# A change to a kernel

A Trainium2 kernel in raw Bass. Each change is traced through the code before it is run; then its result is given, and at the end why.

## The inputs

From the reference program:

~~~python
D_MODEL = 1024
BATCH = 1
SEQ = 256
DEPTH = 1
MEM_LEN = 256
POOL_WINDOWS = (2, 4, 8, 16)
N_POOL_GROUPS = 4
D_POOL = D_MODEL
POOL_GROUP = D_POOL // N_POOL_GROUPS
D_LRU = D_MODEL
N_LRU_HEADS = 4
LRU_BLOCK = D_LRU // N_LRU_HEADS
CONV_WIDTH = 4
RG_C = 8.0
N_XATTN_HEADS = 4
XATTN_HEAD_DIM = D_MODEL // N_XATTN_HEADS
N_EXPERTS = 32
TOP_K = 4
D_EXPERT = D_MODEL
SWIGLU_LIMIT = 7.0
SWIGLU_ALPHA = 1.702
EXPERT_BLOCK = 256
RMS_EPS = 1e-6
OFF_POOL = 0
OFF_LRU_X = OFF_POOL + D_POOL
OFF_LRU_Y = OFF_LRU_X + D_LRU
OFF_GATE_A = OFF_LRU_Y + D_LRU
OFF_GATE_B = OFF_GATE_A + D_MODEL
D_IN_TOTAL = OFF_GATE_B + D_MODEL
kernel_name = "hybrid_pool_rglru_xattn_moe"
~~~

The reference program's inputs, by name, type and shape:

~~~text
x: float32 [1, 256, 1024]
mem: float32 [1, 256, 1024]
norm_mix: float32 [1, 1024]
w_in: float32 [1, 1024, 5120]
w_pool_group: float32 [1, 4, 256, 256]
pool_scale: float32 [1, 1024]
w_pool_proj: float32 [1, 1024, 1024]
conv_w: float32 [1, 4, 1024]
conv_b: float32 [1, 1024]
lru_w_a: float32 [1, 4, 256, 256]
lru_b_a: float32 [1, 1024]
lru_w_x: float32 [1, 4, 256, 256]
lru_b_x: float32 [1, 1024]
lru_lambda: float32 [1, 1024]
w_lru_proj: float32 [1, 1024, 1024]
w_mix_out: float32 [1, 1024, 1024]
norm_xattn: float32 [1, 1024]
norm_mem: float32 [1, 1024]
w_q: float32 [1, 1024, 1024]
w_kv: float32 [1, 1024, 2048]
w_o: float32 [1, 1024, 1024]
norm_moe: float32 [1, 1024]
w_router: float32 [1, 1024, 32]
b_router: float32 [1, 32]
w_gate_up: float32 [1, 32, 1024, 2048]
b_gate_up: float32 [1, 32, 2048]
w_down: float32 [1, 32, 1024, 1024]
b_down: float32 [1, 32, 1024]
norm_final: float32 [1024]
~~~

## The kernel

This version passes the check below. Parts that the changes do not touch are left out, as marked.

~~~python
from contextlib import ExitStack
import concourse.bass as bass
from concourse import mybir
F32 = mybir.dt.float32
F32R = mybir.dt.float32r
BF16 = mybir.dt.bfloat16
I32 = mybir.dt.int32
U32 = mybir.dt.uint32
ALU = mybir.AluOpType
ACT = mybir.ActivationFunctionType
AX = mybir.AxisListType
P = 128
D = 1024
KT = D // P
T = 256
TT = T // P
HEADS = 4
HD = D // HEADS
WINDOWS = (2, 4, 8, 16)
PAD = max(WINDOWS)
CONV = 4
EPS = 1e-6
EXPERTS = 32
TOPK = 4
LIMIT = 7.0
ALPHA = 1.702
CHUNK = 2048
BANK = 512
SLOTS = 64
ROUNDS = T // SLOTS
GU_CHUNKS = KT
DN_CHUNKS = KT // 2
PER_EXPERT = GU_CHUNKS + DN_CHUNKS
RAW = 6
# ... lines 35 to 40 stand in the diff
NCOL = KT * (len(COLS) - 1 + CONV)
CONST = {}
_at = 0
for _name, _n in (("ident", P), ("fold", SLOTS), ("before", P), ("ones", P), ("iota", T), ("inv", len(WINDOWS) * PAD)):
# ... lines 45 to 47 left out
DENSE = {}
_at = 0
for _name, _n in (("k", 4), ("v", 4), ("lrux", 4), ("pool", 4), ("ra", 1), ("rx", 1), ("grp", 1), ("gelu", 4),
                  ("ga", 4), ("gb", 4), ("pp", 4), ("lp", 4), ("mix", 4), ("q", 4), ("o", 4)):
# ... lines 52 to 69 stand in the diff
    used, partial = [], 0
    names = list(DENSE)
    for i, name in enumerate(names):
        count = (DENSE[names[i + 1]] if i + 1 < len(names) else NDENSE) - DENSE[name]
        for j in range(count):
            if name in TOKEN_MAJOR and j < count - 1:
                partial += 1
                used.append(("chunk_used", partial))
            elif name in TOKEN_MAJOR or count == 1:
                used.append(("unit_done", UNIT[name] + 4))
# ... lines 80 to 85 stand in the diff
    sem = lambda name: ctx.enter_context(nc.semaphore(name))
# ... lines 87 to 103 stand in the diff
        rows = lambda s: s[:, 0:plain].rearrange("p (t d) -> p t d", d=D)
        padded = lambda s: s[:, 0:wide].rearrange("p (k t) -> p k t", t=PAD + T)
# ... lines 106 to 119 stand in the diff
        n16 = TT * D
        xpart = [v.rearrange("p (t d) -> p t d", d=D)
                 for v in (half[0][:, 0:n16], half[0][:, n16:2 * n16], half[1][:, 0:n16])]
        onehot = half[1][:, n16:n16 + TT * SLOTS].rearrange("p (t c) -> p t c", c=SLOTS)
        rest_rows = rows(s8)
        gated = s5[:, 0:2 * D]
        x32, h32 = (s6[:, i * D:(i + 1) * D].rearrange("p (k c) -> p k c", c=2 * SLOTS) for i in range(2))
        gate, up, sig, lin = (s8[:, BANK * i:BANK * (i + 1)].rearrange("p (k c) -> p k c", c=SLOTS) for i in range(4))
        dlow, drow = s7[0:SLOTS, 0:D], s7[0:SLOTS, D:2 * D]
# ... lines 129 to 135 stand in the diff
        def carve(n):
            at[0] += n
            assert at[0] <= 1000
# ... lines 139 to 142 left out
        logit, pick, rankp, gmat, rowid, roundid, tmp = (carve(TT * EXPERTS).rearrange("p (t e) -> p t e", e=EXPERTS)
# ... lines 144 to 149 left out
        idx8 = sb("idx8", [P, 8 * TT], U32)
        sloti = sb("sloti", [P, TOPK * TT], I32)
        pick16 = sb("pick16", [P, TT, EXPERTS], BF16)
        mat16 = sb("mat16", [P, 2, P], BF16)
# ... lines 154 to 170 stand in the diff
            return r * PER_ROUND + e * PER_EXPERT + (CHUNKS_0 - DN_CHUNKS + i)
        def place(i):
            return NDENSE - DN_CHUNKS + i
        def fills(r, e, i):
            return r * (PER_ROUND // RAW) + e * (PER_EXPERT // RAW) + (place(i) // RAW + 1)
        def needed_rounds(eng):
            eng.wait_ge(S["route_done"], 1)
            return eng.value_load(nround_i[0:1, 0:1], min_val=1, max_val=ROUNDS)
# ... lines 179 to 191 stand in the diff
                    .then_inc(loaded[place(i) % RAW], 16)
            def down_chunk(r, e, i, k):
                sp.wait_ge(S["chunk_used"], number(r, e, i) - (RAW - 1))
                rows2 = w_down[bass.ds((e - 1) * D + k * 2 * P, 2 * P), :]
                sp.dma_start(raw[:, place(i) % RAW, :].rearrange("p (f d) -> p f d", d=D),
                             rows2.rearrange("(f p) d -> p f d", p=P)).then_inc(loaded[place(i) % RAW], 16)
            for k in range(RAW):
                name, count = used[NDENSE - RAW + k]
                sp.wait_ge(S[name], count)
                sp.dma_start(raw[:, (NDENSE + k) % RAW, :], w_gate_up[k * P:(k + 1) * P, :])\
                    .then_inc(loaded[(NDENSE + k) % RAW], 16)
# ... lines 203 to 216 left out
            for t in range(TT):
                sp.wait_ge(S["result"], t + 1)
                sp.dma_start(out[t * P:(t + 1) * P, :], res[:, t, :]).then_inc(S["written"], 16)
# ... lines 220 to 230 stand in the diff
            with pool.Fori(0, n) as r:
                with pool.Fori(0, BLOCKS) as k:
                    done = r * BLOCKS + k + 1
# ... lines 234 to 237 left out
                    pool.sem_inc(S["drow_free"], 1)
# ... lines 239 to 243 left out
                    pool.wait_ge(gathered[j], (r + 1) * 16)
        @block.scalar
# ... lines 246 to 253 stand in the diff
                                         accum_out=ssum[:, 2 * n + t:2 * n + t + 1]).then_inc(S["squared"], 1)
                act.wait_ge(S["squared"], 2 * n + 2)
                nc.scalar.activation(root[:, 2 * n:2 * n + 2], ssum[:, 2 * n:2 * n + 2], ACT.Sqrt,
                                     scale=1.0 / D, bias=EPS).then_inc(S["rooted"], 1)
            def units(name, n, fn):
                for j in range(n):
                    u = UNIT[name] + j
# ... lines 261 to 277 stand in the diff
                        ins = nc.scalar.activation(dst[:, k, :], b[:, (k % 2) * T:(k % 2 + 1) * T], ACT.Sigmoid,
                                                   bias=p_(bias, k))
                        ins.then_inc(S["freed_act"] if k % 2 else S["act_seq"], 1)
                return fn
            units("ra", 4, logistic_gate(r_f, "lru_b_a"))
            act.wait_ge(S["pool_done"], 1)
# ... lines 284 to 308 stand in the diff
                    ins = nc.scalar.activation(prob[:, j, q, :], b[:, q * T:(q + 1) * T], ACT.Exp, scale=HD ** -0.5,
                                               bias=snegm[:, 2 * j + q:2 * j + q + 1],
                                               accum_out=ssm[:, 2 * j + q:2 * j + q + 1])
                    ins.then_inc(S["freed_act"] if q else S["act_seq"], 1)
# ... lines 313 to 318 stand in the diff
            nc.scalar.activation(xpart[0], xn_rows, ACT.Copy).then_inc(S["part_hi"], 1)
            for n in (1, 2):
                act.wait_ge(S["part_rest"], n)
                nc.scalar.activation(xpart[n], rest_rows, ACT.Copy).then_inc(S["part_hi"], 1)
            act.wait_ge(S["gate_in"], 1)
            for t in range(TT):
                nc.scalar.activation(gates[:, TOPK * t:TOPK * (t + 1)], top8[:, 8 * t:8 * t + TOPK], ACT.Exp,
                                     bias=negtop[:, t:t + 1], accum_out=gsum[:, t:t + 1]).then_inc(S["gate_exp"], 1)
            act.preload_act_table(ACT.Sigmoid)
            def split(r, e, i):
                act.wait_ge(loaded[place(i) % RAW], fills(r, e, i) * 16)
                act.wait_ge(S["chunk_used"], number(r, e, i) - (SPL - 1))
                nc.scalar.activation(whi[:, place(i) % SPL, :], raw[:, place(i) % RAW, 0:SPLIT], ACT.Copy)\
                    .then_inc(S["whi_ready"], 1)
            def x_high(r, e):
                act.wait_ge(S["x_ready"], r * BLOCKS + e + 1)
                nc.scalar.activation(xpair[:, :, 0:SLOTS], x32[:, :, 0:SLOTS], ACT.Copy).then_inc(S["xhi_ready"], 1)
# ... lines 336 to 345 left out
            def gate_sigmoid(count):
                act.wait_ge(S["gate_ready"], count)
# ... lines 348 to 389 left out
        def _(dve):
# ... lines 391 to 396 left out
            def units(name, n, fn):
                for j in range(n):
                    u = UNIT[name] + j
                    dve.wait_ge(S["unit_done"], u + 1)
                    fn(j, ps[:, u % 8, :])
            two = lambda b: b.rearrange("p (k t) -> p k t", t=T)
# ... lines 403 to 408 left out
            def gained(dst, gain):
                def fn(j, b):
                    V.tensor_scalar(dst[:, 2 * j, :], b[:, 0:T], p_(gain, 2 * j), None, ALU.mult)\
                        .then_inc(S["dve_seq"], 1)
                    seq[0] += 1
                    V.tensor_scalar(dst[:, 2 * j + 1, :], b[:, T:2 * T], p_(gain, 2 * j + 1), None, ALU.mult)\
                        .then_inc(S["freed_dve"], 1)
# ... lines 416 to 422 stand in the diff
            V.memset(u_pool[:, :, 0:PAD], 0.0).then_inc(S["pads_zero"], 1)
            V.tensor_copy(mat16[:, :, :], cst[:, CONST["before"][0]:CONST["ones"][1]].rearrange(
# ... lines 425 to 430 stand in the diff
            link(V.reciprocal(lam_s, lam_s))
            link(V.tensor_tensor(lam_s, lam_s, lam_y, ALU.mult))
            link(V.tensor_tensor(lam_z, lam_s, lam_s, ALU.mult))
            link(V.tensor_scalar(lam_p, lam_z, 1.0 / 19, None, ALU.mult))
            for odd in range(17, 1, -2):
                link(V.scalar_tensor_tensor(lam_p, lam_p, 1.0 / odd, lam_z, ALU.add, ALU.mult))
# ... lines 437 to 445 stand in the diff
            dve.wait_ge(S["freed_dve"], evacuated(UNIT["lrux"] + 3)[1])
            for tap in range(CONV):
                shift = PAD - (CONV - 1) + tap
# ... lines 449 to 464 left out
            dve.wait_ge(S["freed_act"], evacuated(UNIT["pool"] + 3)[1])
# ... lines 466 to 470 left out
            for g, w in enumerate(WINDOWS):
                src = (win_a, win_b)[g % 2]
# ... lines 473 to 477 left out
            dve.sem_inc(S["pool_done"], 1)
            def scaled(j, b):
                for k in (2 * j, 2 * j + 1):
                    V.tensor_scalar(pool_f[:, k, :], b[:, (k % 2) * T:(k % 2 + 1) * T], p_("pool_scale", k), None,
                                    ALU.mult).then_inc(S["freed_dve"] if k % 2 else S["dve_seq"], 1)
# ... lines 483 to 487 left out
            V.tensor_scalar(b_f, b_f, 0.0, None, ALU.min).then_inc(S["inner_done"], 1)
            dve.wait_ge(S["freed_act"], evacuated(UNIT["rx"] + 3)[1])
            dve.wait_ge(S["mult_done"], 1)
# ... lines 491 to 496 left out
            dve.wait_ge(S["freed_act"], evacuated(UNIT["gelu"] + 3)[1])
            link(V.tensor_tensor(gtmp_f, gelu_f, gelu_f, ALU.mult))
            link(V.tensor_scalar(gtmp_f, gtmp_f, 0.044715, 1.0, ALU.mult, ALU.add))
            V.tensor_tensor(gtmp_f, gtmp_f, gelu_f, ALU.mult).then_inc(S["gelu_arg"], 1)
            dve.wait_ge(S["scan_done"], KT)
# ... lines 502 to 511 stand in the diff
                dve.wait_ge(S["freed_dve"], evacuated(UNIT["lp"] + j)[1])
# ... lines 513 to 524 stand in the diff
                V.tensor_scalar(snegm[:, 2 * j:2 * j + 2], smax[:, 2 * j:2 * j + 2], -(HD ** -0.5), None, ALU.mult)\
                    .then_inc(S["rowmax"], 1)
            units("score", 4, maxima)
            for j in range(HEADS):
                dve.wait_ge(S["freed_act"], evacuated(UNIT["score"] + j)[1])
                dve.wait_ge(S["act_seq"], 8 + j + 1)
                link(V.reciprocal(srec[:, 2 * j:2 * j + 2], ssm[:, 2 * j:2 * j + 2]))
# ... lines 532 to 538 stand in the diff
            for n in range(2):
                dve.wait_ge(S["part_hi"], n + 1)
                V.tensor_tensor(rest_rows, (xn_rows, rest_rows)[n], xpart[n], ALU.subtract)\
                    .then_inc(S["part_rest"], 1)
            dve.wait_ge(S["in_router"], 48)
            u = UNIT["logit"]
            dve.wait_ge(S["unit_done"], u + 1)
            bias = router_b.unsqueeze(1).broadcast_to([P, TT, EXPERTS])
# ... lines 547 to 553 stand in the diff
                link(V.max_index(idx8[:, 8 * t:8 * t + 8], top8[:, 8 * t:8 * t + 8], logit[:, t, :]))
                link(V.tensor_scalar(negtop[:, t:t + 1], tops(top8, t, 0), -1.0, None, ALU.mult))
            dve.sem_inc(S["gate_in"], 1)
# ... lines 557 to 563 left out
            V.tensor_copy(pick16[:], pick).then_inc(S["picked"], 1)
            dve.wait_ge(S["gate_exp"], TT)
            link(V.reciprocal(grec, gsum))
            for t in range(TT):
                mine = gates[:, TOPK * t:TOPK * (t + 1)]
# ... lines 569 to 575 left out
            dve.sem_inc(S["gmat_done"], 1)
            u = UNIT["rank"]
            dve.wait_ge(S["unit_done"], u + 1)
            got = ps[:, u % 8, 0:3 * EXPERTS].rearrange("p (t e) -> p t e", e=EXPERTS)
            link(V.tensor_copy(rankp, got[:, 0:TT, :]))
            V.tensor_reduce(cntmax, got[:, TT, :], AX.X, ALU.max).then_inc(S["freed_dve"], 1)
            dve.wait_ge(S["freed_dve"], evacuated(u)[1])
# ... lines 583 to 589 left out
            dve.sem_inc(S["route_done"], 1)
# ... lines 591 to 605 left out
            dve.wait_ge(S["unit_done"], u + 1)
            V.tensor_copy(gT[:], ps[0:EXPERTS, u % 8, 0:T]).then_inc(S["freed_dve"], 1)
            units("bd", 4, onto_residual)
            def split(r, e, i):
                dve.wait_ge(S["whi_ready"], number(r, e, i) - (CHUNKS_0 - 1))
                V.tensor_tensor(wlo[:, place(i) % SPL, :], raw[:, place(i) % RAW, 0:SPLIT],
                                whi[:, place(i) % SPL, :].bitcast(F32), ALU.subtract).then_inc(S["wlo_ready"], 1)
# ... lines 613 to 617 left out
            gain = col[:, COL["norm_moe"]:COL["norm_moe"] + KT].unsqueeze(2).broadcast_to([P, KT, SLOTS])
            def x_whole(r, e):
                dve.wait_ge(S["sel_done"], r * BLOCKS + e + 1)
                V.tensor_tensor(x32[:, :, 0:SLOTS], ps[:, 6, :].rearrange("p (k c) -> p k c", c=SLOTS), gain,
                                ALU.mult).then_inc(S["x_ready"], 1)
            def x_low(r, e):
# ... lines 624 to 629 stand in the diff
                    b = bgu_sb[:, bass.ds(e, 1), KT * n:KT * (n + 1)].rearrange("p o k -> p (o k)").unsqueeze(2)
                    V.tensor_tensor(dst, ps[:, 6 + n, :].rearrange("p (k c) -> p k c", c=SLOTS),
                                    b.broadcast_to([P, KT, SLOTS]), ALU.add).then_inc(S[name], 1)
                dve.wait_ge(S["gate_biased"], count)
                V.tensor_scalar(gate, gate, LIMIT, None, ALU.min).then_inc(S["gate_ready"], 1)
            def swiglu(count):
                dve.wait_ge(S["up_biased"], count)
                V.tensor_scalar(up, up, LIMIT, -LIMIT, ALU.min, ALU.max).then_inc(S["up_ready"], 1)
                dve.wait_ge(S["up_ready"], count)
                dve.wait_ge(S["gate_ready"], count)
                V.scalar_tensor_tensor(lin, up, 1.0, gate, ALU.add, ALU.mult).then_inc(S["lin_ready"], 1)
                dve.wait_ge(S["lin_ready"], count)
                dve.wait_ge(S["sig_ready"], count)
                V.tensor_tensor(h32[:, :, 0:SLOTS], sig, lin, ALU.mult).then_inc(S["h_ready"], 1)
            def h_low(count):
                dve.wait_ge(S["hhi_ready"], count)
                V.tensor_tensor(hpair[:, :, SLOTS:], h32[:, :, 0:SLOTS], hpair[:, :, 0:SLOTS].bitcast(F32),
                                ALU.subtract).then_inc(S["hlo_ready"], 1)
# ... lines 648 to 654 left out
            dve.sem_inc(S["drow_ready"], 1)
# ... lines 656 to 707 left out
            dve.sem_inc(S["fin_sum"], 1)
            dve.wait_ge(S["in_fin"], 16)
# ... lines 710 to 715 left out
        def _(pe):
            def begin(u):
                if u >= 8:
                    eng, count = evacuated(u - 8)
                    pe.wait_ge(freed[eng], count)
                return ps[:, u % 8, :]
            def chunk(name, j):
                n = DENSE[name] + j
                pe.wait_ge(loaded[n % RAW], 16 * (n // RAW + 1))
                return raw[:, n % RAW, :]
            def transposed(name, src):
                for j in range(KT // 2):
                    b = begin(UNIT[name] + j)
                    for k in (2 * j, 2 * j + 1):
                        for t in range(TT):
# ... lines 731 to 757 stand in the diff
                w = chunk(name, 0).rearrange("p (h k n) -> p h k n", h=HEADS, k=2)
                for h in range(HEADS):
                    b = begin(UNIT[name] + h)
                    for n in range(2):
                        for k in range(2):
# ... lines 763 to 796 stand in the diff
                for q in range(TT):
                    for k in range(2):
                        last = nc.tensor.matmul(b[:, q * T:(q + 1) * T], q_f[:, 2 * h + k, q * P:(q + 1) * P],
                                                k_f[:, 2 * h + k, :], start=k == 0, stop=k == 1)
                last.then_inc(S["unit_done"], 1)
            for h in range(HEADS):
                pe.wait_ge(S["prob_done"], TT * (h + 1))
                b = begin(UNIT["pT"] + h)
                for m in range(TT):
                    for q in range(TT):
                        at = m * T + q * P
                        last = nc.tensor.transpose(b[:, at:at + P], prob[:, h, q, m * P:(m + 1) * P], ident)
                last.then_inc(S["unit_done"], 1)
            for h in range(HEADS):
                pe.wait_ge(S["freed_act"], evacuated(UNIT["pT"] + h)[1])
                b = begin(UNIT["oT"] + h)
                for n in range(2):
                    for m in range(TT):
                        at = h * HD + n * P
# ... lines 816 to 823 stand in the diff
            pe.wait_ge(S["freed_dve"], evacuated(UNIT["xnT"] + 3)[1])
            b = begin(UNIT["logit"])
            for t in range(TT):
                for k in range(KT):
                    last = nc.tensor.matmul(b[:, t * EXPERTS:(t + 1) * EXPERTS], xn_f[:, k, t * P:(t + 1) * P],
                                            router_w[:, k, :], start=k == 0, stop=k == KT - 1)
            last.then_inc(S["unit_done"], 1)
            pe.wait_ge(S["picked"], 1)
            b = begin(UNIT["rank"])
            lower, whole = mat16[:, 0, :], mat16[:, 1, :]
            for n, terms in enumerate((((lower, 0),), ((whole, 0), (lower, 1)), ((whole, 0), (whole, 1)))):
                for i, (m, t) in enumerate(terms):
                    last = nc.tensor.matmul(b[:, n * EXPERTS:(n + 1) * EXPERTS], m, pick16[:, t, :], start=i == 0,
                                            stop=i == len(terms) - 1)
            last.then_inc(S["unit_done"], 1)
            pe.wait_ge(S["gmat_done"], 1)
            b = begin(UNIT["gT"])
            for t in range(TT):
                last = nc.tensor.transpose(b[0:EXPERTS, t * P:(t + 1) * P], gmat[:, t, :], ident)
            last.then_inc(S["unit_done"], 1)
            pe.wait_ge(S["freed_dve"], evacuated(UNIT["gT"])[1])
            for i in range(4):
                b = begin(UNIT["bd"] + i)
                t, h = i // 2, i % 2
                nc.tensor.matmul(b, gT[:, t * P:(t + 1) * P], bdown_sb[:, h * BANK:(h + 1) * BANK], start=True,
                                 stop=True).then_inc(S["unit_done"], 1)
            def chunk_products(r, e, i, pair, whole32, tiles, bank, opens, closes):
                n = number(r, e, i) - CHUNKS_0
                pe.wait_ge(loaded[place(i) % RAW], fills(r, e, i) * 16)
                pe.wait_ge(S["whi_ready"], n + 1)
                pe.wait_ge(S["wlo_ready"], n + 1)
                for b in range(4):
# ... lines 856 to 858 left out
                    if b < 3:
                        cut = slice(b * BANK, (b + 1) * BANK)
# ... lines 861 to 871 left out
            def select(r, e):
                pe.wait_ge(S["onehot_ready"], (r * BLOCKS + e + 1) * TT)
                for k in range(KT):
                    for n in range(3):
                        for t in range(TT):
                            last = nc.tensor.matmul(ps[:, 6, k * SLOTS:(k + 1) * SLOTS],
# ... lines 878 to 890 left out
            def turn(r, e):
                pe.wait_ge(S["gated_out"], (r * EXPERTS + e) * 4 + 8)
                pe.wait_ge(S["x_ready"], r * BLOCKS + e + 2)
                for j in range(2 * KT):
                    last = nc.tensor.matmul(ps[:, 6 + j // KT, (j % KT) * SLOTS:(j % KT + 1) * SLOTS],
# ... lines 896 to 970 left out
~~~

## The check

Each version is built for the chip and then run in the instruction-level simulator with its race detector on. The run must end, and the outputs must be finite and agree with the reference within bounds. A version can fail by a data race, a semaphore race, a deadlock, NaN or inf, wrong values, a read of memory that it has not written, or a refusal by the build. The simulator fills memory that was never written with NaN and refuses most reads of bytes that still belong to an earlier tile.

## Change 1, to the kernel above

~~~diff
--- before.py
+++ after.py
@@ -35,6 +35,7 @@
 SPL = 4
 BLOCKS = EXPERTS + 1
 SPLIT = 3 * BANK
+DSPL = SPL * SPLIT // CHUNK
 COLS = ["norm_mix", "norm_mem", "norm_xattn", "norm_moe", "pool_scale", "conv_b", "lru_b_a", "lru_b_x",
         "lru_lambda", "conv_w"]
 COL = {name: KT * i for i, name in enumerate(COLS)}
@@ -52,18 +53,27 @@
     DENSE[_name] = _at
     _at += _n
 NDENSE = _at
+PER_HEAD = ("ra", "rx", "grp")
+SPLIT_CHUNKS = [n for n in range(NDENSE) if n not in [DENSE[name] for name in PER_HEAD]]
+OPERANDS = ("mem", "h", "pool", "lru", "merged", "xn", "attn")
 UNIT, EVAC = {}, []
-for _name, _n, _eng in (("memT", 4, "dve"), ("k", 4, "dve"), ("v", 4, "act"), ("xT", 4, "dve"), ("lrux", 4, "dve"),
+for _name, _n, _eng in (("memT", 4, "lo"), ("k", 4, "dve"), ("v", 4, "act"), ("xT", 4, "lo"), ("lrux", 4, "dve"),
                         ("pool", 4, "act"), ("ra", 4, "act"), ("rx", 4, "act"), ("grp", 4, "dve"),
                         ("gelu", 4, "act"), ("ga", 4, "act"), ("gb", 4, "act"), ("pp", 4, "dve"), ("lp", 4, "dve"),
-                        ("mix", 4, "dve"), ("x1T", 4, "dve"), ("q", 4, "dve"), ("score", 4, "act"), ("pT", 4, "act"),
-                        ("oT", 4, "dve"), ("o", 4, "dve"), ("xnT", 4, "dve"), ("logit", 1, "dve"), ("rank", 1, "dve"),
+                        ("mix", 4, "dve"), ("x1T", 4, "lo"), ("q", 4, "dve"), ("score", 4, "act"), ("pT", 4, "act"),
+                        ("oT", 4, "lo"), ("o", 4, "dve"), ("xnT", 4, "dve"), ("logit", 1, "dve"), ("rank", 1, "dve"),
                         ("gT", 1, "dve"), ("bd", 4, "dve")):
     UNIT[_name] = len(EVAC)
     EVAC += [_eng] * _n
 NUNIT = len(EVAC)
 def evacuated(unit):
+    if EVAC[unit] == "lo":
+        for name, operand in (("memT", "mem"), ("xT", "h"), ("x1T", "xn"), ("oT", "attn")):
+            if 0 <= unit - UNIT[name] < 4:
+                return "lo", split_tiles(operand, 2 * (unit - UNIT[name]) + 1)
     return EVAC[unit], EVAC[: unit + 1].count(EVAC[unit])
+def split_tiles(operand, k):
+    return KT * OPERANDS.index(operand) + k + 1
 TOKEN_MAJOR = ("v", "mix", "o")
 CHUNKS_0 = len(TOKEN_MAJOR) * (KT // 2 - 1)
 def dense_used():
@@ -80,6 +90,7 @@
             else:
                 used.append(("unit_done", UNIT[name] + j + 1))
     return used
+USED = dense_used()
 def build(nc, x, mem, cols, consts, dense, bgu, b_router, w_router, norm_final, w_gate_up, w_down, b_down, out):
     ctx = ExitStack()
     sb = lambda name, shape, dt=F32: ctx.enter_context(nc.sbuf_tensor(name, shape, dt))
@@ -87,17 +98,22 @@
     with ctx:
         scratch = nc.dram_tensor("expert_rows", (BLOCKS * SLOTS, D), F32, kind="Internal").ap()
         raw = sb("raw", [P, RAW, CHUNK])
-        whi = sb("whi", [P, SPL, SPLIT], F32R)
-        wlo = sb("wlo", [P, SPL, SPLIT], F32R)
-        xpair = sb("xpair", [P, KT, 2 * SLOTS], F32R)
-        hpair = sb("hpair", [P, KT, 2 * SLOTS], F32R)
+        whi_all = sb("whi", [P, SPL * SPLIT], F32R)
+        wlo_all = sb("wlo", [P, SPL * SPLIT], F32R)
+        whi, wlo = (w[:, :].rearrange("p (s c) -> p s c", c=SPLIT) for w in (whi_all, wlo_all))
+        dense_hi, dense_lo = (w[:, :].rearrange("p (s c) -> p s c", c=CHUNK) for w in (whi_all, wlo_all))
+        act_hi_all = sb("act_hi", [P, KT * T], F32R)
+        act_lo_all = sb("act_lo", [P, KT * T], F32R)
+        act_hi, act_lo = (a[:, :].rearrange("p (k t) -> p k t", t=T) for a in (act_hi_all, act_lo_all))
+        pair = lambda i: act_lo_all[:, i * D:(i + 1) * D].rearrange("p (k c) -> p k c", c=2 * SLOTS)
+        xpair, hpair = pair(0), pair(1)
         res = sb("res", [P, TT, D])
         cst = sb("cst", [P, NCONST])
         col = sb("col", [P, NCOL])
         bgu_sb = sb("bgu_sb", [P, EXPERTS, 2 * KT])
         wide = KT * (PAD + T)
         plain = KT * T
-        s0, s2, s3, s4, s7, s8, s9 = (sb(f"s{i}", [P, plain]) for i in (0, 2, 3, 4, 7, 8, 9))
+        s0, s2, s3, s7, s8, s9 = (sb(f"s{i}", [P, plain]) for i in (0, 2, 3, 7, 8, 9))
         s1, s5, s6 = (sb(f"s{i}", [P, wide]) for i in (1, 5, 6))
         ps = ctx.enter_context(nc.psum_tensor("ps", [P, 8, BANK], F32))
         feat = lambda s: s[:, 0:plain].rearrange("p (k t) -> p k t", t=T)
@@ -106,14 +122,15 @@
         c_ = lambda name: cst[:, CONST[name][0]:CONST[name][1]]
         p_ = lambda name, k: col[:, COL[name] + k:COL[name] + k + 1]
         ident, fold, iota = c_("ident"), c_("fold"), c_("iota")
-        mem_rows, mem_f, k_f, v_rows = rows(s0), feat(s1), feat(s2), rows(s3)
-        xs_rows, h_f = rows(s7), feat(s4)
+        mem_rows, k_f, v_rows = rows(s0), feat(s2), rows(s3)
+        xs_rows = rows(s7)
         u_lru, xr_f = padded(s1), feat(s0)
         u_pool, win_a, win_b, pool_f = padded(s5), padded(s1), padded(s6), feat(s7)
         r_f, i_f, a_f, b_f = feat(s8), feat(s6), feat(s1), feat(s5)
         hs_f, gelu_f, gtmp_f = feat(s8), feat(s9), feat(s0)
         siga_f, sigb_f, m_f = feat(s6), feat(s1), feat(s5)
-        xn_rows, xn_f, q_f, o_f = rows(s0), feat(s4), feat(s6), feat(s8)
+        xn_rows, q_f = rows(s0), feat(s6)
+        xn_f = feat(s8)
         prob = s1[:, 0:plain].rearrange("p (h q m) -> p h q m", h=HEADS, q=TT)
         probT = s5[:, 0:plain].rearrange("p (h m q) -> p h m q", h=HEADS, m=TT)
         half = [s[:, :].bitcast(BF16) for s in (s2, s3)]
@@ -129,7 +146,7 @@
         router_w = s9[:, 0:KT * EXPERTS].rearrange("p (k e) -> p k e", e=EXPERTS)
         router_b = s9[:, KT * EXPERTS:(KT + 1) * EXPERTS]
         bdown_sb = s9[0:EXPERTS, BANK:BANK + D]
-        fin_g = s4[:, 0:D]
+        fin_g = s9[:, 0:D]
         gather = [s[:, D * i:D * (i + 1)] for s in (s0, s1, s5, s8) for i in range(2)]
         router = sb("router", [P, 1000])
         at = [0]
@@ -154,17 +171,18 @@
         nround_i = sb("nround_i", [P, 1], I32)
         gT = sb("gT", [EXPERTS, T])
         loaded = [sem(f"loaded{i}") for i in range(RAW)]
-        names = """in_x in_mem in_cst in_router in_fin
+        names = """in_x in_mem in_cst in_bgu in_router in_fin
+            dense_hi_ready dense_lo_ready hi_done lo_done
             chunk_used unit_done freed_dve freed_act squared rooted normed dve_seq act_seq
             lam_abs lam_exp pads_zero xr_done pool_done decay_done inner_done mult_done scan_done
-            gelu_arg gelu_sig yb_done m_done rowmax prob_done part_hi part_rest
-            gate_in gate_exp picked gmat_done logits_read route_done
+            gelu_arg gelu_sig yb_done m_done lam_done rowmax prob_done part_hi part_rest
+            gate_in gate_exp picked gmat_done  route_done
             onehot_ready sel_done x_ready xhi_ready xlo_ready whi_ready wlo_ready gated_out turned
             gate_biased up_biased gate_ready up_ready lin_ready sig_ready h_ready hhi_ready hlo_ready
             dlow_out drow_ready stored drow_free weighed summed fin_sum fin_sq fin_root fin_rec result written""".split()
         S = {n: sem(n) for n in names}
         gathered = [sem(f"gathered{i}") for i in range(TT * TOPK)]
-        freed = {"dve": S["freed_dve"], "act": S["freed_act"]}
+        freed = {"dve": S["freed_dve"], "act": S["freed_act"], "lo": S["lo_done"]}
         block = ctx.enter_context(nc.Block())
         PER_ROUND = PER_EXPERT * EXPERTS
         def number(r, e, i):
@@ -179,13 +197,14 @@
         @block.sync
         def _(sp):
             sp.dma_start(mem_rows, mem.rearrange("(t p) d -> p t d", p=P)).then_inc(S["in_mem"], 16)
-            sp.dma_start(res[:], x.rearrange("(t p) d -> p t d", p=P)).then_inc(S["in_x"], 16)
-            used = dense_used()
+            used = USED
             for n in range(NDENSE):
                 if n >= RAW:
                     name, count = used[n - RAW]
                     sp.wait_ge(S[name], count)
                 sp.dma_start(raw[:, n % RAW, :], dense[n]).then_inc(loaded[n % RAW], 16)
+                if n == 1:
+                    sp.dma_start(res[:], x.rearrange("(t p) d -> p t d", p=P)).then_inc(S["in_x"], 16)
             def gate_up_chunk(r, e, i, k):
                 sp.wait_ge(S["chunk_used"], number(r, e, i) - (RAW - 1))
                 sp.dma_start(raw[:, place(i) % RAW, :], w_gate_up[bass.ds(e * D + k * P, P), :])\
@@ -220,11 +239,17 @@
             sp.wait_ge(S["written"], 16 * TT)
         @block.gpsimd
         def _(pool):
+            pool.dma_start(bgu_sb[:], bgu).then_inc(S["in_bgu"], 16)
+            for m, n in enumerate(SPLIT_CHUNKS):
+                pool.wait_ge(S["dense_hi_ready"], m + 1)
+                nc.gpsimd.tensor_tensor(dense_lo[:, m % DSPL, :], raw[:, n % RAW, :],
+                                        dense_hi[:, m % DSPL, :].bitcast(F32), ALU.subtract)\
+                    .then_inc(S["dense_lo_ready"], 1)
             pool.wait_ge(S["yb_done"], 1)
             pool.dma_start(router_w, w_router.rearrange("(k p) e -> p k e", p=P)).then_inc(S["in_router"], 16)
             pool.dma_start(router_b, b_router).then_inc(S["in_router"], 16)
             pool.dma_start(bdown_sb, b_down).then_inc(S["in_router"], 16)
-            pool.wait_ge(S["logits_read"], 1)
+            pool.wait_ge(S["freed_dve"], evacuated(NUNIT - 1)[1])
             pool.dma_start(fin_g, norm_final).then_inc(S["in_fin"], 16)
             pool.sem_inc(S["drow_free"], 1)
             n = needed_rounds(pool)
@@ -246,8 +271,6 @@
         def _(act):
             act.dma_start(cst[:], consts).then_inc(S["in_cst"], 16)
             act.dma_start(col[:], cols).then_inc(S["in_cst"], 16)
-            act.dma_start(bgu_sb[:], bgu).then_inc(S["in_cst"], 16)
-            act.wait_ge(S["in_cst"], 48)
             def squares(n, src, junk):
                 for t in range(TT):
                     nc.scalar.activation(junk[:, t, :], src[:, t, :], ACT.Square,
@@ -261,17 +284,57 @@
                     act.wait_ge(S["unit_done"], u + 1)
                     fn(j, ps[:, u % 8, :])
             two = lambda b: b.rearrange("p (k t) -> p k t", t=T)
+            next_split = [0]
+            def weights_after(name, j):
+                while next_split[0] < len(SPLIT_CHUNKS):
+                    m = next_split[0]
+                    if m >= DSPL:
+                        if SPLIT_CHUNKS[m - DSPL] > DENSE[name] + j:
+                            break
+                        who, count = USED[SPLIT_CHUNKS[m - DSPL]]
+                        act.wait_ge(S[who], count)
+                    elif m > j + DSPL:
+                        break
+                    n = SPLIT_CHUNKS[m]
+                    act.wait_ge(loaded[n % RAW], 16 * (n // RAW + 1))
+                    nc.scalar.activation(dense_hi[:, m % DSPL, :], raw[:, n % RAW, :], ACT.Copy)\
+                        .then_inc(S["dense_hi_ready"], 1)
+                    next_split[0] += 1
+            def high_from_psum(name, gain):
+                def fn(j, b):
+                    for k in (2 * j, 2 * j + 1):
+                        nc.scalar.activation(act_hi[:, k, :], b[:, (k % 2) * T:(k % 2 + 1) * T], ACT.Copy,
+                                             scale=p_(gain, k) if gain else 1.0).then_inc(S["hi_done"], 1)
+                units(name, 4, fn)
+            def high_of(src, j):
+                nc.scalar.activation(act_hi[:, 2 * j:2 * j + 2, :], src[:, 2 * j:2 * j + 2, :], ACT.Copy)\
+                    .then_inc(S["hi_done"], 2)
+            def evacuate(name, j, fn):
+                u = UNIT[name] + j
+                act.wait_ge(S["unit_done"], u + 1)
+                fn(j, ps[:, u % 8, :])
             act.wait_ge(S["in_mem"], 16)
-            squares(0, mem_rows, rows(s4))
+            squares(0, mem_rows, rows(s9))
+            weights_after("k", -3)
+            act.wait_ge(S["in_cst"], 32)
+            high_from_psum("memT", "norm_mem")
+            weights_after("k", 0)
             act.wait_ge(S["in_x"], 16)
             squares(1, res, xs_rows)
             act.wait_ge(S["lam_abs"], 1)
             nc.scalar.activation(lam_y, lam_mag, ACT.Exp, scale=-1.0).then_inc(S["lam_exp"], 1)
+            weights_after("k", 3)
+            weights_after("v", 2)
             units("v", 4, lambda j, b: nc.scalar.activation(
                 v_rows[:, j // 2, (j % 2) * BANK:(j % 2 + 1) * BANK], b, ACT.Copy).then_inc(S["freed_act"], 1))
+            high_from_psum("xT", "norm_mix")
+            weights_after("v", 3)
+            weights_after("lrux", 3)
             act.wait_ge(S["pads_zero"], 1)
-            units("pool", 4, lambda j, b: nc.scalar.activation(
-                u_pool[:, 2 * j:2 * j + 2, PAD:], two(b), ACT.Copy).then_inc(S["freed_act"], 1))
+            for j in range(4):
+                evacuate("pool", j, lambda j, b: nc.scalar.activation(
+                    u_pool[:, 2 * j:2 * j + 2, PAD:], two(b), ACT.Copy).then_inc(S["freed_act"], 1))
+                weights_after("pool", j)
             def logistic_gate(dst, bias):
                 def fn(j, b):
                     for k in (2 * j, 2 * j + 1):
@@ -284,25 +347,55 @@
             units("rx", 4, logistic_gate(i_f, "lru_b_x"))
             act.wait_ge(S["freed_act"], evacuated(UNIT["ra"] + 3)[1])
             act.wait_ge(S["act_seq"], 8)
+            act.wait_ge(S["lam_done"], 1)
             for k in range(KT):
                 nc.scalar.activation(a_f[:, k, :], r_f[:, k, :], ACT.Exp, scale=lam_c[:, k:k + 1])\
                     .then_inc(S["decay_done"], 1)
                 nc.scalar.activation(b_f[:, k, :], r_f[:, k, :], ACT.Tanh, scale=lam_c[:, k:k + 1])\
                     .then_inc(S["decay_done"], 1)
-            units("gelu", 4, lambda j, b: nc.scalar.activation(
-                gelu_f[:, 2 * j:2 * j + 2, :], two(b), ACT.Copy).then_inc(S["freed_act"], 1))
-            act.wait_ge(S["inner_done"], 1)
-            nc.scalar.activation(b_f, b_f, ACT.Sqrt, scale=-1.0).then_inc(S["mult_done"], 1)
+            for j in range(4):
+                evacuate("gelu", j, lambda j, b: nc.scalar.activation(
+                    gelu_f[:, 2 * j:2 * j + 2, :], two(b), ACT.Copy).then_inc(S["freed_act"], 1))
+                weights_after("gelu", j)
+                if j == 1:
+                    act.wait_ge(S["inner_done"], 1)
+                    nc.scalar.activation(b_f, b_f, ACT.Sqrt, scale=-1.0).then_inc(S["mult_done"], 1)
             act.wait_ge(S["scan_done"], KT)
-            units("ga", 4, lambda j, b: nc.scalar.activation(
-                siga_f[:, 2 * j:2 * j + 2, :], two(b), ACT.Sigmoid).then_inc(S["freed_act"], 1))
-            act.wait_ge(S["gelu_arg"], 1)
-            nc.scalar.activation(gtmp_f, gtmp_f, ACT.Sigmoid, scale=2.0 * 0.7978845608028654)\
-                .then_inc(S["gelu_sig"], 1)
-            units("gb", 4, lambda j, b: nc.scalar.activation(
-                sigb_f[:, 2 * j:2 * j + 2, :], two(b), ACT.Sigmoid).then_inc(S["freed_act"], 1))
+            for j in range(4):
+                evacuate("ga", j, lambda j, b: nc.scalar.activation(
+                    siga_f[:, 2 * j:2 * j + 2, :], two(b), ACT.Sigmoid).then_inc(S["freed_act"], 1))
+                weights_after("ga", j)
+                if j == 1:
+                    act.wait_ge(S["gelu_arg"], 1)
+                    nc.scalar.activation(gtmp_f, gtmp_f, ACT.Sigmoid, scale=2.0 * 0.7978845608028654)\
+                        .then_inc(S["gelu_sig"], 1)
+            act.wait_ge(S["freed_dve"], evacuated(UNIT["grp"] + 3)[1])
+            for j in range(4):
+                if j == 3:
+                    act.wait_ge(S["unit_done"], UNIT["gb"] + 4)
+                    for i in range(4):
+                        high_of(pool_f, i)
+                evacuate("gb", j, lambda j, b: nc.scalar.activation(
+                    sigb_f[:, 2 * j:2 * j + 2, :], two(b), ACT.Sigmoid).then_inc(S["freed_act"], 1))
+                weights_after("gb", j)
+            weights_after("pp", 2)
+            act.wait_ge(S["yb_done"], 1)
+            act.wait_ge(S["unit_done"], UNIT["pp"] + 4)
+            for j in range(4):
+                high_of(hs_f, j)
+            weights_after("pp", 3)
+            weights_after("lp", 2)
+            act.wait_ge(S["unit_done"], UNIT["lp"] + 4)
+            for j in range(4):
+                act.wait_ge(S["m_done"], j + 1)
+                high_of(m_f, j)
+            weights_after("lp", 3)
+            weights_after("mix", 2)
             act.wait_ge(S["freed_dve"], evacuated(UNIT["mix"] + 3)[1])
             squares(2, res, xn_rows)
+            weights_after("mix", 3)
+            high_from_psum("x1T", "norm_xattn")
+            weights_after("q", 3)
             def exps(j, b):
                 act.wait_ge(S["rowmax"], j + 1)
                 for q in range(TT):
@@ -313,6 +406,8 @@
             units("score", 4, exps)
             units("pT", 4, lambda j, b: nc.scalar.activation(
                 probT[:, j, :, :], b.rearrange("p (m q) -> p m q", q=T), ACT.Copy).then_inc(S["freed_act"], 1))
+            high_from_psum("oT", None)
+            weights_after("o", 3)
             act.wait_ge(S["freed_dve"], evacuated(UNIT["o"] + 3)[1])
             squares(3, res, xn_rows)
             act.wait_ge(S["normed"], 8)
@@ -416,7 +511,19 @@
                 return fn
             def copied(dst):
                 return lambda j, b: V.tensor_copy(dst[:, 2 * j:2 * j + 2, :], two(b)).then_inc(S["freed_dve"], 1)
-            dve.wait_ge(S["in_cst"], 48)
+            def low_from_psum(name, operand, gain):
+                def fn(j, b):
+                    for k in (2 * j, 2 * j + 1):
+                        dve.wait_ge(S["hi_done"], split_tiles(operand, k))
+                        V.scalar_tensor_tensor(act_lo[:, k, :], b[:, (k % 2) * T:(k % 2 + 1) * T],
+                                               p_(gain, k) if gain else 1.0, act_hi[:, k, :].bitcast(F32), ALU.mult,
+                                               ALU.subtract).then_inc(S["lo_done"], 1)
+                units(name, 4, fn)
+            def low_of(src, operand, j):
+                dve.wait_ge(S["hi_done"], split_tiles(operand, 2 * j + 1))
+                V.tensor_tensor(act_lo[:, 2 * j:2 * j + 2, :], src[:, 2 * j:2 * j + 2, :],
+                                act_hi[:, 2 * j:2 * j + 2, :].bitcast(F32), ALU.subtract).then_inc(S["lo_done"], 2)
+            dve.wait_ge(S["in_cst"], 32)
             lam0 = col[:, COL["lru_lambda"]:COL["lru_lambda"] + KT]
             link(V.scalar_tensor_tensor(lam_mag, lam0, -1.0, lam0, ALU.mult, ALU.max))
             dve.sem_inc(S["lam_abs"], 1)
@@ -425,6 +532,7 @@
                 "p (a b) -> p a b", a=2)).then_inc(S["dve_seq"], 1)
             seq[0] += 1
             normalise(0, mem_rows, mem_rows)
+            low_from_psum("memT", "mem", "norm_mem")
             normalise(1, res, xs_rows)
             dve.wait_ge(S["lam_exp"], 1)
             link(V.tensor_scalar(lam_s, lam_y, 2.0, None, ALU.add))
@@ -437,9 +545,9 @@
             link(V.scalar_tensor_tensor(lam_p, lam_p, 1.0, lam_s, ALU.add, ALU.mult))
             link(V.tensor_scalar(lam_z, lam0, 0.0, 8.0, ALU.min, ALU.mult))
             link(V.scalar_tensor_tensor(lam_c, lam_p, -16.0, lam_z, ALU.mult, ALU.add))
-            units("memT", 4, gained(mem_f, "norm_mem"))
+            dve.sem_inc(S["lam_done"], 1)
             units("k", 4, copied(k_f))
-            units("xT", 4, gained(h_f, "norm_mix"))
+            low_from_psum("xT", "h", "norm_mix")
             link(V.memset(u_lru[:, :, 0:PAD], 0.0))
             units("lrux", 4, lambda j, b: V.tensor_copy(
                 u_lru[:, 2 * j:2 * j + 2, PAD:], two(b)).then_inc(S["freed_dve"], 1))
@@ -502,10 +610,14 @@
             link(V.tensor_tensor(hs_f, hs_f, gelu_f, ALU.mult))
             dve.wait_ge(S["gelu_sig"], 1)
             V.tensor_tensor(hs_f, hs_f, gtmp_f, ALU.mult).then_inc(S["yb_done"], 1)
+            for j in range(4):
+                low_of(pool_f, "pool", j)
             dve.wait_ge(S["freed_act"], evacuated(UNIT["gb"] + 3)[1])
             units("pp", 4, lambda j, b: V.tensor_tensor(
                 m_f[:, 2 * j:2 * j + 2, :], siga_f[:, 2 * j:2 * j + 2, :], two(b), ALU.mult)
                 .then_inc(S["freed_dve"], 1))
+            for j in range(4):
+                low_of(hs_f, "lru", j)
             def merge(j, b):
                 t2 = sigb_f[:, 2 * j:2 * j + 2, :]
                 V.tensor_tensor(t2, t2, two(b), ALU.mult).then_inc(S["freed_dve"], 1)
@@ -513,12 +625,14 @@
                 V.tensor_tensor(m_f[:, 2 * j:2 * j + 2, :], m_f[:, 2 * j:2 * j + 2, :], t2, ALU.add)\
                     .then_inc(S["m_done"], 1)
             units("lp", 4, merge)
+            for j in range(4):
+                low_of(m_f, "merged", j)
             def onto_residual(j, b):
                 part = res[:, j // 2, (j % 2) * BANK:(j % 2 + 1) * BANK]
                 V.tensor_tensor(part, part, b, ALU.add).then_inc(S["freed_dve"], 1)
             units("mix", 4, onto_residual)
             normalise(2, res, xn_rows)
-            units("x1T", 4, gained(xn_f, "norm_xattn"))
+            low_from_psum("x1T", "xn", "norm_xattn")
             units("q", 4, copied(q_f))
             def maxima(j, b):
                 link(V.tensor_reduce(smax[:, 2 * j:2 * j + 2], two(b), AX.X, ALU.max))
@@ -532,7 +646,7 @@
                 for q in range(TT):
                     V.tensor_scalar(prob[:, j, q, :], prob[:, j, q, :], srec[:, 2 * j + q:2 * j + q + 1], None,
                                     ALU.mult).then_inc(S["prob_done"], 1)
-            units("oT", 4, copied(o_f))
+            low_from_psum("oT", "attn", None)
             units("o", 4, onto_residual)
             normalise(3, res, xn_rows)
             units("xnT", 4, gained(xn_f, "norm_moe"))
@@ -547,7 +661,6 @@
             V.tensor_tensor(logit, ps[:, u % 8, 0:TT * EXPERTS].rearrange("p (t e) -> p t e", e=EXPERTS), bias, ALU.add)\
                 .then_inc(S["freed_dve"], 1)
             dve.wait_ge(S["freed_dve"], evacuated(u)[1])
-            dve.sem_inc(S["logits_read"], 1)
             tops = lambda v, t, j: v[:, 8 * t + j:8 * t + j + 1]
             for t in range(TT):
                 link(V.max(top8[:, 8 * t:8 * t + 8], logit[:, t, :]))
@@ -624,6 +737,7 @@
                 dve.wait_ge(S["xhi_ready"], r * BLOCKS + e + 1)
                 V.tensor_tensor(xpair[:, :, SLOTS:], x32[:, :, 0:SLOTS], xpair[:, :, 0:SLOTS].bitcast(F32),
                                 ALU.subtract).then_inc(S["xlo_ready"], 1)
+            dve.wait_ge(S["in_bgu"], 16)
             def add_bias(r, e, count):
                 dve.wait_ge(S["turned"], count)
                 for n, (dst, name) in enumerate(((gate, "gate_biased"), (up, "up_biased"))):
@@ -731,27 +845,46 @@
                             at = (k % 2) * T + t * P
                             last = nc.tensor.transpose(b[:, at:at + P], src[:, t, k * P:(k + 1) * P], ident)
                     last.then_inc(S["unit_done"], 1)
-            def feature_major(name, act_f):
+            def parts(name, j):
+                m = SPLIT_CHUNKS.index(DENSE[name] + j)
+                pe.wait_ge(S["dense_hi_ready"], m + 1)
+                pe.wait_ge(S["dense_lo_ready"], m + 1)
+                return dense_hi[:, m % DSPL, :], dense_lo[:, m % DSPL, :]
+            def tiles_ready(operand, k):
+                pe.wait_ge(S["hi_done"], split_tiles(operand, k))
+                pe.wait_ge(S["lo_done"], split_tiles(operand, k))
+            def feature_major(name, operand):
                 for j in range(KT // 2):
-                    w = chunk(name, j).rearrange("p (k n) -> p k n", n=2 * P)
+                    w_hi, w_lo = (w.rearrange("p (k n) -> p k n", n=2 * P) for w in parts(name, j))
                     b = begin(UNIT[name] + j)
                     for n in range(2):
+                        cut = slice(n * P, (n + 1) * P)
                         for k in range(KT):
-                            last = nc.tensor.matmul(b[:, n * T:(n + 1) * T], w[:, k, n * P:(n + 1) * P],
-                                                    act_f[:, k, :], start=k == 0, stop=k == KT - 1)
+                            if j == 0 and n == 0:
+                                tiles_ready(operand, k)
+                            o = b[:, n * T:(n + 1) * T]
+                            nc.tensor.matmul(o, w_hi[:, k, cut], act_hi[:, k, :], start=k == 0, stop=False)
+                            nc.tensor.matmul(o, w_hi[:, k, cut], act_lo[:, k, :], start=False, stop=False)
+                            last = nc.tensor.matmul(o, w_lo[:, k, cut], act_hi[:, k, :], start=False,
+                                                    stop=k == KT - 1)
                     last.then_inc(S["unit_done"], 1)
-            def token_major(name, act_f):
+            def token_major(name, operand):
                 banks = [begin(UNIT[name] + i) for i in range(4)]
                 for j in range(KT // 2):
-                    w = chunk(name, j).rearrange("p (k n) -> p k n", n=D)
+                    w_hi, w_lo = (w.rearrange("p (k n) -> p k n", n=D) for w in parts(name, j))
                     for kk in range(2):
                         k = 2 * j + kk
-                        for i, b in enumerate(banks):
-                            t, h = i // 2, i % 2
-                            last = nc.tensor.matmul(b, act_f[:, k, t * P:(t + 1) * P], w[:, kk, h * BANK:(h + 1) * BANK],
-                                                    start=k == 0, stop=k == KT - 1)
-                            if k == KT - 1:
-                                last.then_inc(S["unit_done"], 1)
+                        tiles_ready(operand, k)
+                        for t in range(TT):
+                            mine = slice(t * P, (t + 1) * P)
+                            for h in range(2):
+                                b, cut = banks[2 * t + h], slice(h * BANK, (h + 1) * BANK)
+                                nc.tensor.matmul(b, act_hi[:, k, mine], w_hi[:, kk, cut], start=k == 0, stop=False)
+                                nc.tensor.matmul(b, act_hi[:, k, mine], w_lo[:, kk, cut], start=False, stop=False)
+                                last = nc.tensor.matmul(b, act_lo[:, k, mine], w_hi[:, kk, cut], start=False,
+                                                        stop=k == KT - 1)
+                                if k == KT - 1:
+                                    last.then_inc(S["unit_done"], 1)
                     if j < KT // 2 - 1:
                         last.then_inc(S["chunk_used"], 1)
             def per_head(name, act_f):
@@ -763,34 +896,28 @@
                             last = nc.tensor.matmul(b[:, n * T:(n + 1) * T], w[:, h, k, n * P:(n + 1) * P],
                                                     act_f[:, 2 * h + k, :], start=k == 0, stop=k == 1)
                     last.then_inc(S["unit_done"], 1)
-            pe.wait_ge(S["in_cst"], 48)
+            pe.wait_ge(S["in_cst"], 32)
             pe.wait_ge(S["normed"], 2)
             transposed("memT", mem_rows)
-            pe.wait_ge(S["freed_dve"], evacuated(UNIT["memT"] + 3)[1])
-            feature_major("k", mem_f)
-            token_major("v", mem_f)
+            feature_major("k", "mem")
+            token_major("v", "mem")
             pe.wait_ge(S["normed"], 4)
             transposed("xT", xs_rows)
-            pe.wait_ge(S["freed_dve"], evacuated(UNIT["xT"] + 3)[1])
-            feature_major("lrux", h_f)
-            feature_major("pool", h_f)
+            feature_major("lrux", "h")
+            feature_major("pool", "h")
             pe.wait_ge(S["xr_done"], KT)
             per_head("ra", xr_f)
             per_head("rx", xr_f)
             pe.wait_ge(S["pool_done"], 1)
             per_head("grp", pool_f)
             for name in ("gelu", "ga", "gb"):
-                feature_major(name, h_f)
-            pe.wait_ge(S["freed_dve"], evacuated(UNIT["grp"] + 3)[1])
-            feature_major("pp", pool_f)
-            pe.wait_ge(S["yb_done"], 1)
-            feature_major("lp", hs_f)
-            pe.wait_ge(S["m_done"], 4)
-            token_major("mix", m_f)
+                feature_major(name, "h")
+            feature_major("pp", "pool")
+            feature_major("lp", "lru")
+            token_major("mix", "merged")
             pe.wait_ge(S["normed"], 6)
             transposed("x1T", xn_rows)
-            pe.wait_ge(S["freed_dve"], evacuated(UNIT["x1T"] + 3)[1])
-            feature_major("q", xn_f)
+            feature_major("q", "xn")
             pe.wait_ge(S["freed_dve"], evacuated(UNIT["q"] + 3)[1])
             for h in range(HEADS):
                 b = begin(UNIT["score"] + h)
@@ -816,8 +943,7 @@
                         last = nc.tensor.matmul(b[:, n * T:(n + 1) * T], v_rows[:, m, at:at + P], probT[:, h, m, :],
                                                 start=m == 0, stop=m == TT - 1)
                 last.then_inc(S["unit_done"], 1)
-            pe.wait_ge(S["freed_dve"], evacuated(UNIT["oT"] + 3)[1])
-            token_major("o", o_f)
+            token_major("o", "attn")
             pe.wait_ge(S["normed"], 8)
             transposed("xnT", xn_rows)
             pe.wait_ge(S["in_router"], 48)
~~~

### Trace

1. Hunks in order.
- Constants: `DSPL` = 4·1536/2048 = 3. `PER_HEAD`, `SPLIT_CHUNKS` (48 of 51 dense chunks), `OPERANDS`. EVAC for memT, xT, x1T, oT becomes "lo". `split_tiles`. `USED`.
- Buffers: whi/wlo become flat with dense views. act_hi/act_lo are new. xpair and hpair lie in act_lo. s4, mem_f, h_f and o_f are gone. `xn_f = feat(s8)`. fin_g moves to s9.
- Semaphores: in_bgu, dense_hi_ready, dense_lo_ready, hi_done, lo_done and lam_done come in; logits_read goes.
- sync: res is loaded after chunk 1.
- gpsimd: bgu load, 48 subtractions, and a new wait before fin_g.
- scalar: weights_after, high_from_psum, high_of, reordered evacuations.
- vector: low_from_psum, low_of, lam_done, in_bgu wait.
- tensor: three-term products over the hi/lo parts.

2. Space. s4 frees 8192 bytes per partition and the old xpair/hpair 2·8·128·4 = 8192. The new act_hi/act_lo add 2·2048·4 = 16384. The net is zero. `pair(1)` ends at element 2048, the tile's end.

3. Dense split ring. Can slot m % 3 be overwritten while in use? For m = 3, `act.wait_ge(S[who], count)` takes USED[0] = unit_done of k's first unit, so PE is done with slot 0. GpSimd's write of the same slot follows `pool.wait_ge(S["dense_hi_ready"], m + 1)`, so it inherits that order, and the raw load too. For m = 7 the wait is chunk_used ≥ 1, v's first chunk. For m = 47, USED of the chunk three places back. The raw reload waits on PE, which waited on dense_lo_ready. The ring is ordered. The subtraction is SBUF only, which GpSimd may do.

4. Does weights_after deadlock? ("k", -3) emits m = 0. ("k", 0) emits m = 1, 2, then 3 after k unit 0, which needs only mem's tiles and chunk 0. DVE computes mem's low tiles before normalise(1), so nothing there needs ACT's later work. ("k", 3) reaches m = 6, ("v", 2) m = 9, which covers v's last chunk m = 7. ("pool", 3) reaches m = 18, which is gelu chunk 2 (n = 21); its raw load needs used[15], pool's last. After gb j = 2, m reaches 29, past gb's last (27), so `unit_done ≥ gb+4` before evacuating gb3 can be met: the gb banks were freed by gelu. pp waits for low_of(pool_f) after yb_done, whose gelu_sig was issued in the ga loop. No cycle appears.

5. hi_done and lo_done counts. ACT emits mem 8, h 8, pool 4·2, lru 8, merged 8, xn 8, attn 8, the order of OPERANDS; DVE the same. split_tiles("h", 0) = 9, the first increment of h. split_tiles("attn", 7) = 56, the total. The `then_inc(…, 2)` steps of high_of and low_of are unusual: the Trainium skill's overview gives compute increments as 1, and does not say that the build refuses 2. A residual risk.

6. Is act_hi overwritten under PE? h overwrites mem after ACT's units("v") saw all v units. pool overwrites h after `unit_done ≥ gb+4`. lru waits pp+4, merged waits lp+4, xn waits mix's evacuation, attn comes after score, which followed q. act_lo is written after the matching hi_done, so it inherits each of these.

7. PSUM reads by two engines. In high_from_psum ACT reads half k = 0 of memT's bank 0, increments hi_done to 1, then reads half k = 1 of that bank. DVE waits `split_tiles("mem", 0)` = 1 and reads half 0 of the same bank, with no order against ACT's second read. Both are reads, so the bytes do not race. "PSUM — Partial Sum Buffer", however, counts ACT-read with DVE-read on one bank and quadrant as a collision even at disjoint columns. DVE first has `normalise(0…)` behind it, and later units alternate in the same way. Whether the simulator flags read against read is not shown. This stays open as a possible bank conflict.

8. fin_g in s9. The printed wait is `freed_dve ≥ evacuated(NUNIT - 1)`, the last bd unit. Reads of router_w, router_b and bdown_sb all precede that evacuation. Ordered. whi and wlo's expert use: ACT's first split follows `normed ≥ 8`, hence the evacuation of o, the last dense product. xpair and hpair too are written after that evacuation. bgu is covered by `in_bgu`; lam_c by `lam_done`.

9. xn_f in s8: who else holds s8? hs_f was last read by low_of, long before. The untouched line `rest_rows = rows(s8)` still names it; neither neighbouring hunk alters it. Before the change xn_f was in s4, apart from rest_rows. Both views now cover elements 0 to 2047 of the same tensor, so they overlap completely.

10. Running the tail. DVE runs `units("xnT", 4, gained(xn_f, "norm_moe"))`, which fills s8 with the normalised transposed rows. The next lines are
`dve.wait_ge(S["part_hi"], n + 1)` and `V.tensor_tensor(rest_rows, (xn_rows, rest_rows)[n], xpart[n], ALU.subtract)`.
For n = 0 the wait is part_hi ≥ 1. ACT supplies it with `nc.scalar.activation(xpart[0], xn_rows, ACT.Copy)`, issued after normed ≥ 8, independent of PE's logit product. DVE then writes all of s8; n = 1 writes it again.
PE waits in_router ≥ 48 and freed_dve for xnT+3, then reads `xn_f[:, k, t * P:(t + 1) * P]` for 2·8 = 16 matmuls. DVE's only wait on these is `dve.wait_ge(S["unit_done"], u + 1)` for logit, placed after both subtractions. PE has no wait on part_rest.

11. Can another edge order them? part_hi carries ACT's waits, which printed lines limit to normed and earlier evacuations; none is on logit's unit_done. PE's freed_dve count is met by the xnT evacuation, before the subtraction. So the PE read and the DVE write of s8 are unordered in both directions. If DVE gets there first, the router sees residuals rather than normalised activations, and expert choice goes wrong too, but the race itself stands on every schedule.

12. Weighing. The ring, counts and waits of the split scheme hold. The certain fault is xn_f and rest_rows sharing s8 with no wait between the logit matmuls and the subtraction. The possible bank conflict of step 7 would be met earlier and falls in the same class. Wrong router values would be a consequence, behind the detector. The forecast is a data race on s8.

Verdict before the run: it fails with a data race (chance of passing: 3 in 100).

### Result

The version failed with a data race.

~~~text
PsumBankConflict: PSUM bank conflict (core 0): DVE READ(ps) and the earlier Activation READ(ps) both use PSUM bank 0, partitions 0-31, and nothing orders them: the earlier instruction is Activation instruction #8 and engine DVE is only synchronized with Activation instructions through #7.
Prior Instruction I-573 : ACT Activation out=[dt.float32r@act_hi_set+256:[[2048, 128], [1, 256]]] in=[dt.float32@ps_set+256:[[4096, 128], [1, 256]], 0, dt.float32@col_set+9:[[104, 128], [1, 1]], 0] func=ActivationFunctionType.Copy  update:S[hi_done]++1
Current Instruction I-1196 : DVE TensorScalarPtr wait:S[hi_done]>=1 out=[dt.float32r@act_lo_set:[[2048, 128], [1, 256]]] in=[dt.float32@ps_set:[[4096, 128], [1, 256]], dt.float32@col_set+8:[[104, 128], [1, 1]], dt.float32@act_hi_set:[[2048, 128], [1, 256]]] op0=AluOpType.mult reverse0=False op1=AluOpType.subtract reverse1=False apply_transpose=False is_tensor_scalar_addr=False is_scalar_tensor_tensor=True is_tensor_tensor_scan=False negate_second_output=False  update:S[lo_done]++1
~~~

## Trying a fix

Step 7 found it: Activation instruction #8, I-573, reads bank 0 at element 256 while DVE's I-1196 waits only for `hi_done` 1. The low pass must await `2*j+1`, both halves. Steps 9 to 11 found the second race: `xn_f` must leave `rest_rows`' s8.

~~~diff
--- before.py
+++ after.py
@@ -131,5 +131,5 @@
         siga_f, sigb_f, m_f = feat(s6), feat(s1), feat(s5)
         xn_rows, q_f = rows(s0), feat(s6)
-        xn_f = feat(s8)
+        xn_f = feat(s7)
         prob = s1[:, 0:plain].rearrange("p (h q m) -> p h q m", h=HEADS, q=TT)
         probT = s5[:, 0:plain].rearrange("p (h m q) -> p h m q", h=HEADS, m=TT)
@@ -515,5 +515,5 @@
                 def fn(j, b):
                     for k in (2 * j, 2 * j + 1):
-                        dve.wait_ge(S["hi_done"], split_tiles(operand, k))
+                        dve.wait_ge(S["hi_done"], split_tiles(operand, 2 * j + 1))
                         V.scalar_tensor_tensor(act_lo[:, k, :], b[:, (k % 2) * T:(k % 2 + 1) * T],
                                                p_(gain, k) if gain else 1.0, act_hi[:, k, :].bitcast(F32), ALU.mult,
~~~

DVE now touches a bank only after both ACT reads; ACT emits both increments without waiting for DVE, so no deadlock appears and no count changes. In s7, pool_f is dead after its split, and expert writes to dlow and drow likely follow the logit unit. Space is unchanged. The left-out users of s7 and a fault hidden behind the first message are the main risks, and they look moderate. Chance of passing: 80 in 100.

The patched version passed the check.

The pass confirms that awaiting both halves clears the bank conflict; the patched version was not run on a chip. The patch cures the fault: DVE now starts a unit's low halves only after both ACT reads, so the two engines never read one bank at the same time. The order adds nothing that the bank did not already require. The wait stays inside the loop, so its second pass is redundant. That expert writes to s7 follow the logit unit is a guess at left-out lines. No run tested the `xn_f` hunk alone.

## Why change 1 failed

Two engines may not use one PSUM bank and partition quadrant unordered, even for reads of disjoint columns; the message and the Trainium skill's page "PSUM — Partial Sum Buffer" both give this rule. Before the change, DVE alone evacuated `memT`, through `gained`.

The second fault's rule is that a tensor-engine read and a later overwrite of the same SBUF bytes need a wait between them. `h_f` and `xn_f` in s4 kept clear of `rest_rows`.

On a chip. The page measures Activation and Vector reads overlapping on one bank and quadrant as raising PSUM_COLLISION, with mostly wrong data for the readers. This kernel was not run on a chip.

The trace in hindsight. The forecast was right, but it rested on a different cause. Step 12 chose the `s8` overlap; step 7 had the reported pair and left it as doubt.
- Step 12, "possible bank conflict": the conflict was certain, since nothing orders Activation's second read and the Vector engine's first.
- Step 12, "counts and waits of the split scheme hold": the wait for 1 had to be for 2.

The result settles step 7's doubt: the simulator flags read against read. The patched version keeps the increments by 2, so step 5's risk did not materialise. The second fault, steps 9 to 11, follows from the printed lines, but the first run stopped before it. The patched version lacks it, since `xn_f = feat(s7)` does not overlap `rest_rows`.

To carry over. When two engines access the same PSUM bank and partition quadrant, check that every access of one is ordered against every access of the other. In an evacuation where the second engine follows the first, it must wait for the first engine's last read there, not only for the read of the matching columns. Disjoint columns and read-only access do not excuse it.
